# A change to a kernel

A Trainium2 kernel in raw Bass. Each change is traced through the code before it is run; then its result is given, and at the end why.

## The inputs

From the reference program:

~~~python
D_MODEL = 2048
BATCH = 1
SEQ = 256
DEPTH = 1
N_BRANCH = 4
MIX_W = D_MODEL // 4
POOL_GROUPS = 4
POOL_WINDOWS = (2, 4, 8, 16)
POOL_GC = MIX_W // POOL_GROUPS
POOL_OUT = D_MODEL // POOL_GROUPS
CONF_W = MIX_W
CONF_KERNEL = 31
SC_W = MIX_W
SC_KERNEL = 3
FN_GROUPS = 4
FN_GC = MIX_W // FN_GROUPS
OFF_A = 0
OFF_B = OFF_A + MIX_W
OFF_C = OFF_B + 2 * CONF_W
OFF_D = OFF_C + 3 * SC_W
OFF_G = OFF_D + MIX_W
N_IN = OFF_G + N_BRANCH * D_MODEL
N_GROUPS = 4
EXPERTS_PER_GROUP = 8
N_EXPERTS = N_GROUPS * EXPERTS_PER_GROUP
TOP_K = 2
D_EXPERT = D_MODEL // 4
EXPERT_BLOCK = 128
EPS = 1e-6
kernel_name = "hybrid_pool_conformer_shortconv_fnet_hmoe_adaln"
_drawn_inputs = setup_inputs
def setup_inputs(seed: int = 0) -> dict:
    key = jax.random.key(seed)
    ks = iter(jax.random.split(key, 32))
    L, D = DEPTH, D_MODEL
    def nrm(shape, scale):
        return jax.random.normal(next(ks), shape, jnp.float32) * scale
    return {
        "x": nrm((BATCH, SEQ, D), 1.0),
        "c": nrm((BATCH, D), 1.0),
        "ada_w": nrm((L, D, 6 * D), 0.5 * D ** -0.5),
        "ada_b": nrm((L, 6 * D), 0.01),
        "norm1_g": 1.0 + nrm((L, D), 0.02),
        "w_in": nrm((L, D, N_IN), D ** -0.5),
        "pool_w": nrm((L, POOL_GROUPS, POOL_GC, POOL_OUT), POOL_GC ** -0.5),
        "pool_scale": 1.0 + nrm((L, D), 0.02),
        "conf_dw_w": nrm((L, CONF_KERNEL, CONF_W), CONF_KERNEL ** -0.5),
        "conf_dw_b": nrm((L, CONF_W), 0.01),
        "conf_ln_g": 1.0 + nrm((L, CONF_W), 0.02),
        "conf_ln_b": nrm((L, CONF_W), 0.01),
        "conf_w_out": nrm((L, CONF_W, D), CONF_W ** -0.5),
        "sc_conv_w": nrm((L, SC_KERNEL, SC_W), SC_KERNEL ** -0.5),
        "sc_w_out": nrm((L, SC_W, D), SC_W ** -0.5),
        "fnet_w_out": nrm((L, MIX_W, D), MIX_W ** -0.5),
        "w_o": nrm((L, D, D), D ** -0.5),
        "norm2_g": 1.0 + nrm((L, D), 0.02),
        "rg_w": nrm((L, D, N_GROUPS), D ** -0.5),
        "rg_b": nrm((L, N_GROUPS), 0.01),
        "re_w": nrm((L, D, N_EXPERTS), D ** -0.5),
        "re_b": nrm((L, N_EXPERTS), 0.01),
        "exp_w1": nrm((L, N_EXPERTS, D, D_EXPERT), D ** -0.5),
        "exp_w3": nrm((L, N_EXPERTS, D, D_EXPERT), D ** -0.5),
        "exp_w2": nrm((L, N_EXPERTS, D_EXPERT, D), D_EXPERT ** -0.5),
        "final_g": 1.0 + nrm((D,), 0.02),
    }
def setup_inputs(seed=0):
    import zlib
    import numpy as np
    out = dict(_drawn_inputs(seed))
    spreads = {}
    factors = {'pool_scale': 16.62,
     'conf_dw_b': 8.0,
     'conf_ln_g': 21.099,
     'conf_ln_b': 34.809,
     'rg_b': 22.033,
     're_b': 30.777,
     'final_g': 7.459,
     'norm2_g': 4.314}
    for name, (base, spread) in spreads.items():
        noise = np.random.default_rng([zlib.crc32(name.encode()), seed]).standard_normal(out[name].shape)
        drawn = base * np.exp(spread * noise) if base else spread * noise
        out[name] = __import__('jax').numpy.asarray(drawn.astype(out[name].dtype))
    for name, factor in factors.items():
        out[name] = (out[name] * factor).astype(out[name].dtype)
    return out
~~~

## The kernel

This version passes the check below. Parts that the changes do not touch are left out, as marked.

~~~python
from contextlib import ExitStack
import concourse.bass as bass
from concourse import mybir
F32 = mybir.dt.float32
F32R = mybir.dt.float32r
BF16 = mybir.dt.bfloat16
I32 = mybir.dt.int32
ALU = mybir.AluOpType
ACT = mybir.ActivationFunctionType
AX_X = mybir.AxisListType.X
P = 128
D = 2048
S = 256
KT = D // P
TT = S // P
MIX = D // 4
MT = MIX // P
N_BRANCH = 4
GROUPS, PER_GROUP = 4, 8
NE = GROUPS * PER_GROUP
F = D // 4
FT = F // P
CONF_K, SC_K = 31, 3
EPS = 1e-6
POOL_WINDOWS = (2, 4, 8, 16)
OFF_A, OFF_B, OFF_C, OFF_D, OFF_G = 0, MIX, 3 * MIX, 6 * MIX, 7 * MIX
SLOT = 4096
N_SLOT = 7
W_SLOTS = 4
BW = 4
ADA_SLOTS = 2
ADA_FIRST = 4
NWIN = 64
MAXWIN = S // NWIN
PIECES = 16
RING2 = 4
PAIRS = S * 2
PADDED = PAIRS + NWIN
MAXPASS = NE + (PAIRS - 1) // (NWIN + 1)
NPT = MAXPASS + 1
C_N1, C_ADA, C_N2 = 0, 16, 112
C_PS, C_DWB, C_LNG, C_LNB, C_SCW = 128, 144, 148, 152, 156
C_DW = 168
N_COL = C_DW + CONF_K * MT
SH1, SC1, GT1, SH2, SC2, GT2 = range(6)
K_ID, K_ONE, K_TRI, K_IO8 = 0, 128, 256, 384
K_II, K_IDX, K_PASS = 400, 464, 465
N_KEEP = K_PASS + MAXPASS
N_MIXC = 1024 * 3 + 256
def build(nc, x, c, ada_w, ada_b, norm1_g, w_in, pool_w, pool_scale, conf_dw_w, conf_dw_b, conf_ln_g,
          conf_ln_b, branch_w, sc_conv_w, w_o, norm2_g, rg_w, rg_b, re_w, re_b, exp_w1, exp_w3,
          exp_w2, final_g, keep_consts, mix_consts, iota_const, out):
    with ExitStack() as ctx:
        def sb(name, shape, dt=F32):
            return ctx.enter_context(nc.sbuf_tensor(name, shape, dt))
        def sem(name):
            return ctx.enter_context(nc.semaphore(name))
# ... lines 58 to 60 left out
        r_b = sb("r_b", [P, KT * S])
        r_m = sb("r_m", [P, 4096 + 2048 + 2176 + 2048])
        r_c = sb("r_c", [P, N_MIXC])
        keep = sb("keep", [P, N_KEEP])
        col = sb("col", [P, N_COL])
        mod = sb("mod", [P, 6, KT])
        scale1 = sb("scale1", [P, KT])
        scale2 = sb("scale2", [P, KT])
        ccol = sb("ccol", [P, KT])
        stat = sb("stat", [P, 32])
        def slot(s):
            return ring[:, s, :]
# ... lines 73 to 89 left out
        YS = r_m[:, 0:KT * PADDED].rearrange("p (c j) -> p c j", c=KT)
        e0 = KT * PADDED
        rw = r_m[:, e0:e0 + KT * 36].rearrange("p (c n) -> p c n", c=KT)
        silu_sb = r_m[:, e0 + 576:e0 + 832]
        pool_c = r_c[:, 0:2048].rearrange("p (s q t) -> p s q t", s=TT, q=4)
        dftp = r_c[:, 2048:3072].rearrange("p (s n) -> p s n", s=TT)
        dftc = r_c[:, 3072:3328]
        def at(name, shape, dt, offset):
            return nc.alloc_sbuf_tensor_at(name, shape, dt, offset=base + offset)
        def chunk(s):
            return ring[:, s // 2, (s % 2) * 2048:(s % 2 + 1) * 2048]
        w_hi = at("w_hi", [P, 2, 1024], F32R, 65536)
        w_lo = at("w_lo", [P, 2, 1024], F32R, 73728)
        xe = at("xe", [P, KT, 2 * NWIN], F32R, 81920)
        xparts = at("xparts", [P, 3, TT, D], BF16, 90112)
        sel = r_c[:, 0:576].bitcast(BF16).rearrange("p (t j) -> p t j", t=TT)
        sel_e = r_c[:, 576:640].bitcast(BF16).rearrange("p (t n) -> p t n", t=TT)
        wT = r_c[:, 640:1664].rearrange("p (i t) -> p i t", i=4)
        hid = r_c[:, 1664:2176].rearrange("p (f n) -> p f n", f=FT)
        xs = r_c[:, 2176:3200].rearrange("p (c n) -> p c n", c=KT)
        h_sb = [r_b[:, 0:512], r_b[:, 512:1024]]
        selw = r_b[:, 1024:3072]
        fgrow = r_b[:, 2048:4096]
        squares = r_b[:, 0:2048]
        remain = r_b
        ii = keep[:, K_II:K_II + 64]
# ... lines 116 to 128 left out
        etab = sb("etab", [1, NPT], I32)
        otab = sb("otab", [1, NPT + 1], I32)
# ... lines 131 to 133 left out
        ps = ctx.enter_context(nc.psum_tensor("ps", [P, 8, 512], F32))
        def tiles(b, n=2):
            return ps[:, b:b + n, :].rearrange("p b (h t) -> p (b h) t", t=S)
# ... lines 137 to 187 left out
        selw_t = sem("selw_t")
        wT_ready = sem("wT_ready")
        w13_in = [sem(f"w13_in{i}") for i in range(RING2)]
        w2_in = [sem(f"w2_in{i}") for i in range(RING2)]
        hi_done = sem("hi_done")
        lo_done = sem("lo_done")
        piece_used = sem("piece_used")
        w2_used = sem("w2_used")
        sel_ready = sem("sel_ready")
        gathered = sem("gathered")
        xe_step = sem("xe_step")
        xs_ready = sem("xs_ready")
        xhi_done = sem("xhi_done")
        xe_ready = sem("xe_ready")
        h1_saved = sem("h1_saved")
        h3_saved = sem("h3_saved")
        t1_done = sem("t1_done")
        t3_done = sem("t3_done")
        silu_done = sem("silu_done")
        hid_ready = sem("hid_ready")
        ye_saved = sem("ye_saved")
# ... lines 209 to 230 left out
        e1_v = exp_w1.rearrange("e (k p) n -> e p k n", p=P)
        e3_v = exp_w3.rearrange("e (k p) n -> e p k n", p=P)
        e2_v = exp_w2.rearrange("e (k p) n -> e p k n", p=P)
        UNIT_COLS = [OFF_B + MIX, OFF_B, OFF_C + MIX, OFF_C + 2 * MIX, OFF_C, OFF_D, OFF_A]
        N_UNIT = len(UNIT_COLS)
# ... lines 236 to 238 left out
        UNITS = N_UNIT + 16
        def u_bank(n):
            return 4 * (n % 2)
        def y_bank(n):
            return 4 * (n % 2) + 2
        block = ctx.enter_context(nc.Block())
        @block.sync
        def _(sp):
            def load_ada(v, k, s, done):
                sp.dma_start(slot(s).rearrange("p (k n) -> p k n", k=2),
                             ada_v[:, 2 * k:2 * k + 2, bass.ds(v * D, D)]).then_inc(done, 16)
            def load_w(q, half, first):
                sp.dma_start(slot(q % W_SLOTS).rearrange("p (k n) -> p k n", k=8),
                             win_v[:, 8 * half:8 * half + 8, bass.ds(first, MIX)]
                             ).then_inc(w_in_sem[q % W_SLOTS], 16)
# ... lines 254 to 295 left out
                sp.wait_ge(w_used, WO0 + n - W_SLOTS + 1)
                sp.dma_start(slot((WO0 + n) % W_SLOTS).rearrange("p (k n) -> p k n", k=2),
                             wo_v[:, 2 * n:2 * n + 2, :]).then_inc(w_in_sem[(WO0 + n) % W_SLOTS], 16)
            def load_w13(e, c, p):
                src = (e1_v, e3_v)[c // 4][bass.ds(e, 1), :, 4 * (c % 4):4 * (c % 4) + 4, :]
                sp.dma_start(chunk(c % 4).rearrange("p (k n) -> p k n", k=4), src.rearrange("e p k n -> (e p) k n")
                             ).then_inc(w13_in[c % 4], 16)
            def load_w2(e, j):
                src = e2_v[bass.ds(e, 1), :, j, :]
                sp.dma_start(chunk(4 + j), src.rearrange("e p n -> (e p) n")).then_inc(w2_in[j], 16)
            for s in (2, 3, 0, 1):
                if s == 1:
                    sp.wait_ge(wo_done, 8)
                else:
                    sp.wait_ge(w_used, WO0 + 5 + (s - 2) % 4)
                for h in range(2):
                    if s < 2:
                        load_w13(0, 2 * s + h, 0)
                    else:
                        load_w2(0, 2 * (s - 2) + h)
            sp.wait_ge(table_ready, 1)
            n_pass = sp.value_load(ntab[0:1, 0:1], min_val=NE, max_val=MAXPASS)
            with sp.Fori(0, MAXPASS) as p:
                with sp.If(p < n_pass):
                    e = sp.value_load(etab[0:1, bass.ds(p, 1)], min_val=0, max_val=NE - 1)
                    with sp.If(p > 0):
                        for c in range(4):
                            sp.wait_ge(lo_done, 16 * p + 2 * c + 2)
                            load_w13(e, c, p)
                    for c in range(4, 8):
                        sp.wait_ge(lo_done, 16 * p + 2 * c + 2)
                        load_w13(e, c, p)
                    with sp.If(p > 0):
                        for j in range(4):
                            sp.wait_ge(w2_used, 4 * p + j + 1)
                            load_w2(e, j)
            sp.wait_ge(selw_t, 1)
            sp.dma_start(fgrow, final_g.rearrange("(o d) -> o d", o=1).broadcast_to([P, D])).then_inc(fg_in, 16)
            for t in range(TT):
                sp.wait_ge(fin_ready, t + 1)
# ... lines 336 to 338 left out
        def _(pool):
            pool.dma_start(r_c[:, :], mix_consts).then_inc(mixc_in, 16)
            flat = "p t d -> p (t d)"
            for i in range(2):
                pool.wait_ge(parts_act, i + 1)
                dst = remain[:, :] if i == 0 else xparts[:, 2, :, :].rearrange(flat)
                if i == 0:
                    pool.wait_ge(h2_t, 8)
                nc.gpsimd.tensor_tensor(dst, r_b[:, :], xparts[:, i, :, :].rearrange(flat),
                                        ALU.subtract).then_inc(parts_sub, 1)
        @block.tensor
        def _(pe):
# ... lines 351 to 366 left out
            def sum_ada(n, bank):
                pe.wait_ge(acc_step, 16 * (n + 1))
                for k in range(KT):
                    last = mm(ps[:, bank, k:k + 1], acc[:, k * P:(k + 1) * P], ones[:, 0:1], start=True, stop=True)
                last.then_inc(summed, 1)
# ... lines 372 to 389 left out
            def unit_N(n, loaded):
                for half in range(2):
                    q = (2 * n + half) % W_SLOTS
                    pe.wait_ge(w_in_sem[q], loaded)
                    w = slot(q).rearrange("p (k n) -> p k n", k=8)
                    for kk in range(8):
                        k = 8 * half + kk
                        for t in range(TT):
                            last = mm(ps[:, u_bank(n) + t, :], hT[:, k, t * P:(t + 1) * P], w[:, kk, :],
                                      start=(k == 0), stop=(k == KT - 1))
                    last.then_inc(w_used, 1)
# ... lines 401 to 435 left out
            def gate_y(n, kts, lhs, rhs):
                y = tiles(y_bank(n))
                for f in range(4):
                    for k in range(kts):
                        last = mm(y[:, f, :], lhs(k, f), rhs(k), start=(k == 0), stop=(k == kts - 1))
                return last
# ... lines 442 to 532 left out
            mm(ps[0:32, 2, 0:P], mall[:, 0, :], ones, start=True, stop=False)
            mm(ps[0:32, 2, 0:P], mall[:, 1, :], ones, start=False, stop=True).then_inc(pos_done, 1)
            pe.wait_ge(cnt_ready, 1)
            mm(ps[:, 3, 0:32], ct[:, 0, :], tri[0:32, 0:32], start=True, stop=True)
            mm(ps[0:32, 3, 32:33], tri[0:32, 0:32], ct[:, 0, 0:1], start=True, stop=True)
            mm(ps[0:32, 3, 33:34], tri[0:32, 0:32], ct[:, 1, 0:1], start=True, stop=True).then_inc(start_done, 1)
            pe.wait_ge(pass_hot, 1)
            mm(ps[0:1, 2, 0:MAXPASS], keep[0:32, K_IDX:K_IDX + 1], eh[:, 0, :], start=True, stop=True)
            mm(ps[0:1, 2, 64:64 + MAXPASS], ones[0:32, 0:1], eh[:, 1, :], start=True, stop=True)
            mm(ps[0:1, 2, 128:129], ones[0:32, 0:1], ct[:, 1, 0:1], start=True, stop=True).then_inc(pass_done, 1)
            gat = ps[:, 0:2, :].rearrange("p b (c n) -> p (b c) n", n=NWIN)
            ye = ps[:, 4:8, :].rearrange("p b (c n) -> p (b c) n", n=P)
            def gather():
                for k in range(KT):
                    for t in range(TT):
                        for i in range(3):
                            last = mm(gat[:, k, :], xparts[:, i, t, k * P:(k + 1) * P], sel_e[:, t, :],
                                      start=(t == 0 and i == 0), stop=(t == TT - 1 and i == 2))
                last.then_inc(gathered, 1)
            def turn(m):
                pe.wait_ge((h1_saved, h3_saved)[m], p + 1)
                for f in range(FT):
                    last = mm(ps[:, 2 + m, f * NWIN:(f + 1) * NWIN], h_sb[m][:, f * P:(f + 1) * P], ii,
                              start=True, stop=True)
                last.then_inc((t1_done, t3_done)[m], 1)
            pe.sem_inc(piece_used, 2)
            pe.sem_inc(w2_used, 4)
            pe.wait_ge(sel_ready, 1)
            pe.wait_ge(parts_sub, 2)
            gather()
            pe.wait_ge(selw_ready, 1)
            for i in range(4):
                for t in range(TT):
                    last = nc.tensor.transpose(tiles(4)[:, i, t * P:(t + 1) * P],
                                               selw[:, t * PAIRS + i * P:t * PAIRS + (i + 1) * P], ident)
            last.then_inc(selw_t, 1)
            pe.wait_ge(wT_ready, 1)
            n_pass = pe.value_load(ntab[0:1, 0:1], min_val=NE, max_val=MAXPASS)
            with pe.Fori(0, MAXPASS) as p:
                with pe.If(p < n_pass):
                    pe.wait_ge(xe_ready, p + 1)
                    for i in range(PIECES):
                        pe.wait_ge(lo_done, 16 * p + i + 1 + 8)
                        for kk in range(2):
                            k = 2 * (i % 8) + kk
                            for part in (w_hi, w_lo):
                                last = mm(ps[:, 2 + i // 8, :], xe[:, k, :], part[:, i % 2, kk * F:(kk + 1) * F],
                                          start=(k == 0 and part is w_hi), stop=(k == KT - 1 and part is w_lo))
                        last.then_inc(piece_used, 1)
                        if i == 11:
                            turn(0)
                    pe.wait_ge(sel_ready, p + 2)
                    gather()
                    turn(1)
                    pe.wait_ge(hid_ready, p + 1)
                    for j in range(4):
                        pe.wait_ge(w2_in[j], 16 * p + 16)
                        for m in range(KT):
                            last = mm(ye[:, m, :], chunk(4 + j)[:, m * P:(m + 1) * P], hid[:, j, :],
                                      start=(j == 0 and m % 4 == 0), stop=(j == FT - 1), skip_group_check=True)
                        last.then_inc(w2_used, 1)
            for i in range(4):
                b = 4 * (i % 2)
                if i == 0:
# ... lines 597 to 617 left out
        def _(act):
            A = nc.scalar.activation
# ... lines 620 to 633 left out
            for dst, src in small:
                act.dma_start(dst, src).then_inc(const_in, 16)
            act.wait_ge(x_loaded, 16)
            for t in range(TT):
# ... lines 638 to 642 left out
            for t in range(TT):
                A(x_in[:, t, :], x_in[:, t, :], ACT.Copy, scale=stat[:, 2 + t:3 + t]).then_inc(xn_ready, 1)
            for b in range(8):
                act.wait_ge(xT_done, b + 1)
                A(r_h[:, b * 512:(b + 1) * 512], ps[:, b, :], ACT.Copy).then_inc(xT_saved, 1)
            act.wait_ge(mod_ready, 2)
            act.wait_ge(xT_saved, 8)
# ... lines 650 to 656 left out
            act.wait_ge(unit_saved, 2)
            A(tmp[0], ps[:, 0:2, :], ACT.Copy).then_inc(unit_saved, 1)
            act.wait_ge(conv_done, 2)
            act.wait_ge(sc_done, 1)
# ... lines 661 to 668 left out
            act.wait_ge(unit_saved, 5)
            A(tmp[0], ps[:, 4:6, :], ACT.Copy).then_inc(unit_saved, 1)
            act.wait_ge(w_used, 2 * (7))
            A(tmp[1], ps[:, 0:2, :], ACT.Copy).then_inc(unit_saved, 1)
            for q in range(4):
                act.wait_ge(dft_done, q + 1)
                act.wait_ge(ln_sum, 2)
                A(pq[:, q, :], ps[:, (2, 3, 6, 7)[q], :], ACT.Copy).then_inc(dft_saved, 1)
            act.wait_ge(pool_done, 1)
            A(r_b[:, 0:1024], ps[:, 0:2, :], ACT.Copy).then_inc(pool_ready, 1)
            def gate(done, n, y_before):
                act.wait_ge(w_used, 2 * (done))
                act.wait_ge(y_saved, y_before)
                A(tmp[n % 2], ps[:, u_bank(n):u_bank(n) + 2, :], ACT.Sigmoid).then_inc(unit_saved, 1)
            for j in range(4):
                gate(N_UNIT + j + 1, N_UNIT + j, max(j - 1, 0))
                if j == 0:
                    act.wait_ge(dft_done, 5)
                    A(r_b[:, 3072:4096], ps[:, 2:4, :], ACT.Copy).then_inc(dft_saved, 1)
            with act.Fori(1, N_BRANCH) as g:
                for j in range(4):
                    gate(N_UNIT + j + 1 + 4 * g, N_UNIT + j, 4 * g + j - 1)
            act.wait_ge(row_done, 1)
            act.wait_ge(y_saved, 16)
            A(gt1row, ps[:, 4:8, :], ACT.Copy).then_inc(row_saved, 1)
            for t in range(TT):
                act.wait_ge(x1_ready, 4 * t + 4)
                act.wait_ge(sq_done, 2 + t)
                A(junk, x1[:, t, :], ACT.Square, accum_out=stat[:, 4 + t:5 + t]).then_inc(sq_done, 1)
            for t in range(TT):
# ... lines 699 to 701 left out
                act.wait_ge(root_done, 3 + t)
                A(xn2[:, t, :], x1[:, t, :], ACT.Copy, scale=stat[:, 6 + t:7 + t]).then_inc(xn2_ready, 1)
            act.wait_ge(xn2_ready, 2)
            act.wait_ge(x1_ready, 8)
            A(xparts[:, 0, :, :], xn2, ACT.Copy).then_inc(parts_act, 1)
            for b in range(0, 8, 2):
                act.wait_ge(h2_t, b + 1)
                for k in (2 * b, 2 * b + 1):
                    A(h2T[:, k, :], tiles(b, 1)[:, k % 2, :], ACT.Identity, bias=mod[:, SH2, k:k + 1],
                      scale=scale2[:, k:k + 1]).then_inc(h2_ready, 1)
            act.wait_ge(r_ask, 1)
            A(r8[:, :, 1, 0:4], r8[:, :, 0, 0:4], ACT.Exp).then_inc(r_exp, 1)
            act.wait_ge(r_ask, 2)
            A(rs[:, 8, :], rs[:, 7, :], ACT.Exp).then_inc(r_exp, 1)
            act.wait_ge(parts_sub, 1)
            A(xparts[:, 1, :, :].rearrange("p t d -> p (t d)"), remain[:, :], ACT.Copy).then_inc(parts_act, 1)
            act.wait_ge(table_ready, 1)
            A(sel_e, sel[:, :, 0:NWIN], ACT.Copy).then_inc(sel_ready, 1)
            act.wait_ge(xs_ready, 1)
            A(xe[:, :, 0:NWIN], xs, ACT.Copy).then_inc(xhi_done, 1)
            act.wait_ge(selw_t, 1)
            A(wT[:, :, :], tiles(4), ACT.Copy).then_inc(wT_ready, 1)
            n_pass = act.value_load(ntab[0:1, 0:1], min_val=NE, max_val=MAXPASS)
            with act.Fori(0, MAXPASS) as p:
                with act.If(p < n_pass):
                    off = act.value_load(otab[0:1, bass.ds(p + 2, 1)], min_val=0, max_val=PAIRS)
                    act.wait_ge(gathered, p + 1)
                    A(sel_e, sel[:, :, bass.ds(off, NWIN)], ACT.Copy).then_inc(sel_ready, 1)
                    for i in range(PIECES):
                        if i == 10:
                            act.wait_ge(piece_used, 16 * p + 8 + 2)
                            A(h_sb[0], ps[:, 2, :], ACT.Copy).then_inc(h1_saved, 1)
                        if i == 14:
                            act.wait_ge(t1_done, p + 1)
                            A(silu_sb, ps[:, 2, 0:FT * NWIN], ACT.Silu).then_inc(silu_done, 1)
                        if i % 2 == 0:
                            act.wait_ge(w13_in[i // 2 % 4], 32 * p + 16 * (i // 8) + 16)
                        act.wait_ge(piece_used, 16 * p + i + 1)
                        A(w_hi[:, i % 2, :], chunk(i // 2 % 4)[:, (i % 2) * 1024:(i % 2 + 1) * 1024], ACT.Copy
                          ).then_inc(hi_done, 1)
                    act.wait_ge(xs_ready, p + 2)
                    A(xe[:, :, 0:NWIN], xs, ACT.Copy).then_inc(xhi_done, 1)
            yn = ring[:, 0:2, :].rearrange("p s (i d) -> p (s i) d", d=D)
            for i in range(4):
                b = 4 * (i % 2)
                act.wait_ge(yT_done, i + 1)
                A(yn[:, i, 0:1024], ps[:, b:b + 2, :], ACT.Copy).then_inc(yT_savedA, 1)
            for t in range(TT):
                for n in range(4):
# ... lines 751 to 758 left out
        def _(v):
            V = nc.vector
            steps = [0]
            def step(ins):
                steps[0] += 1
                ins.then_inc(chain_v, 1)
                v.wait_ge(chain_v, steps[0])
# ... lines 766 to 771 left out
            V.reciprocal(stat[:, 2:4], stat[:, 2:4]).then_inc(inv_ready, 1)
            def ada_chunk(s, k, first):
                w = slot(s).rearrange("p (k n) -> p k n", k=2)
                for i in range(2):
                    kk = 2 * k + i
                    if kk == 0:
                        ins = V.tensor_scalar(acc, w[:, i, :], ccol[:, kk:kk + 1], None, ALU.mult)
                    else:
                        ins = V.scalar_tensor_tensor(out=acc, in0=w[:, i, :], scalar=ccol[:, kk:kk + 1], in1=acc,
                                                     op0=ALU.mult, op1=ALU.add)
                    yield ins
# ... lines 783 to 795 left out
            V.scalar_tensor_tensor(out=scale1[:, :], in0=mod[:, SC1, :], scalar=1.0, in1=col[:, C_N1:C_N1 + KT],
                                   op0=ALU.add, op1=ALU.mult).then_inc(cols_ready, 1)
            V.memset(r_m[:, 6144:6144 + MT * (S + CONF_K - 1) + MT * (S + SC_K - 1)], 0.0).then_inc(cols_ready, 1)
            v.wait_ge(cols_ready, 4)
            v.wait_ge(w_used, 2 * (2))
# ... lines 801 to 841 left out
            V.tensor_tensor(brT[:, 1, :, :], brT[:, 1, :, :], mrow.unsqueeze(1).broadcast_to([P, MT, S]),
                            ALU.subtract).then_inc(conv_done, 1)
            v.wait_ge(w_used, 2 * (5))
            V.tensor_tensor(brT[:, 2, :, :], tiles(0), z, ALU.mult).then_inc(unit_saved, 1)
# ... lines 846 to 852 left out
            def ada_two(i, j):
                for k in (2 * j, 2 * j + 1):
                    if k == 0:
                        v.wait_ge(summed, 2 + i)
                    v.wait_ge(ada2_in[k % 2], 16 * (k // 2 + 1) + 64 * i)
                    for a, ins in enumerate(ada_chunk(5 + k % 2, k, k == 0)):
                        ins.then_inc(acc_step, 1)
                        v.wait_ge(acc_step, 2 * ADA0 + 2 * k + a + 1 + 16 * i)
# ... lines 861 to 908 left out
            for b in range(1, 8, 2):
                v.wait_ge(h2_t, b + 1)
                for k in (2 * b, 2 * b + 1):
                    V.tensor_scalar(h2T[:, k, :], tiles(b, 1)[:, k % 2, :], scale2[:, k:k + 1], mod[:, SH2, k:k + 1],
                                    ALU.mult, ALU.add).then_inc(h2_ready, 1)
            def b8(ap, n):
                return ap.unsqueeze(2).broadcast_to([P, TT, n])
            def first_of(out_hot, key, least, n):
                step(V.scalar_tensor_tensor(out=key, in0=key, scalar=-float(PER_GROUP), in1=io8[:, :, 0:n],
                                            op0=ALU.mult, op1=ALU.add))
                step(V.tensor_reduce(least, key, AX_X, ALU.min))
                step(V.tensor_tensor(out_hot, key, b8(least, n), ALU.is_equal))
            v.wait_ge(logit_done, 1)
            step(V.tensor_copy(lg[:, :, :], ps[:, 0, 0:72].rearrange("p (t n) -> p t n", t=TT)))
            step(V.tensor_reduce(rs[:, 0, :], lg[:, :, 0:4], AX_X, ALU.max))
            V.tensor_tensor(r8[:, :, 0, 0:4], lg[:, :, 0:4], b8(rs[:, 0, :], 4), ALU.subtract).then_inc(r_ask, 1)
            ghot = r8[:, :, 2, 0:4]
            step(V.tensor_tensor(ghot, lg[:, :, 0:4], b8(rs[:, 0, :], 4), ALU.is_equal))
# ... lines 927 to 1012 left out
                step(V.tensor_scalar(sw2, iota, rs[:, 14, t:t + 1], rs[:, 12, t:t + 1], ALU.is_equal, ALU.mult))
                step(V.tensor_tensor(sw, sw, sw2, ALU.add))
            v.sem_inc(selw_ready, 1)
            gat = ps[:, 0:2, :].rearrange("p b (c n) -> p (b c) n", n=NWIN)
            ye = ps[:, 4:8, :].rearrange("p b (c n) -> p (b c) n", n=P)[:, :, 0:NWIN]
            def wide(ap):
                return ap.unsqueeze(2).broadcast_to([P, KT, NWIN])
            def tokens(n):
                v.wait_ge(gathered, n)
                V.tensor_tensor(xs, gat, wide(scale2[:, :]), ALU.mult).then_inc(xe_step, 1)
                v.wait_ge(xe_step, n)
                V.tensor_tensor(xs, xs, wide(mod[:, SH2, :]), ALU.add).then_inc(xs_ready, 1)
                v.wait_ge(xhi_done, n)
                V.tensor_tensor(xe[:, :, NWIN:2 * NWIN], xs, xe[:, :, 0:NWIN].bitcast(F32), ALU.subtract
                                ).then_inc(xe_ready, 1)
            def save_output(off):
                V.tensor_tensor(YS[:, :, bass.ds(off, NWIN)], ye, wide(mod[:, GT2, :]), ALU.mult).then_inc(ye_saved, 1)
            v.wait_ge(h2_ready, 16)
            step(V.memset(hid, 0.0))
            v.sem_inc(lo_done, 8)
            tokens(1)
            n_pass = v.value_load(ntab[0:1, 0:1], min_val=NE, max_val=MAXPASS)
            with v.Fori(0, MAXPASS) as p:
                with v.If(p < n_pass):
                    for i in range(PIECES):
                        if i == 2:
                            with v.If(p > 0):
                                off = v.value_load(otab[0:1, bass.ds(p, 1)], min_val=0, max_val=PAIRS)
                                v.wait_ge(w2_used, 4 * p + 4)
                                save_output(off)
                        v.wait_ge(hi_done, 16 * p + i + 1)
                        V.tensor_tensor(w_lo[:, i % 2, :], chunk(i // 2 % 4)[:, (i % 2) * 1024:(i % 2 + 1) * 1024],
                                        w_hi[:, i % 2, :].bitcast(F32), ALU.subtract).then_inc(lo_done, 1)
                    v.wait_ge(piece_used, 16 * p + 16 + 2)
                    V.tensor_copy(h_sb[1], ps[:, 3, :]).then_inc(h3_saved, 1)
                    v.wait_ge(silu_done, p + 1)
                    v.wait_ge(t3_done, p + 1)
                    V.tensor_tensor(hid[:, :, 0:NWIN], silu_sb.rearrange("p (f n) -> p f n", f=FT),
                                    ps[:, 3, 0:FT * NWIN].rearrange("p (f n) -> p f n", f=FT), ALU.mult
                                    ).then_inc(hid_ready, 1)
                    tokens(p + 2)
            last_off = v.value_load(otab[0:1, bass.ds(n_pass, 1)], min_val=0, max_val=PAIRS)
            v.wait_ge(w2_used, 4 * n_pass + 4)
            save_output(last_off)
            v.wait_ge(ye_saved, n_pass)
            v.sem_inc(yT_savedV, 1)
            yn = ring[:, 0:2, :].rearrange("p s (i d) -> p (s i) d", d=D)
            for i in range(4):
# ... lines 1061 to 1078 left out
def constants():
# ... lines 1080 to 1085 left out
    keep[:, 384:400] = np.tile(np.arange(8), 2)
# ... lines 1087 to 1103 left out
    iota = np.tile(np.arange(512, dtype=np.float32), (P, 1))
    return keep, np.ascontiguousarray(mix), iota
_INS = ["x", "c", "ada_w", "ada_b", "norm1_g", "w_in", "pool_w", "pool_scale", "conf_dw_w", "conf_dw_b", "conf_ln_g",
        "conf_ln_b", "branch_w", "sc_conv_w", "w_o", "norm2_g", "rg_w", "rg_b", "re_w", "re_b", "exp_w1", "exp_w3",
        "exp_w2", "final_g"]
def kernel(**inputs):
# ... lines 1110 to 1117 left out
    for name in _INS:
# ... lines 1119 to 1123 left out
        args.append(nc.dram_tensor(f"in_{name}", a.shape, _mybir.dt.from_np(a.dtype), kind="ExternalInput").ap())
    for name, a in zip(("keep_consts", "mix_consts", "iota_const"), constants()):
        arrays[f"in_{name}"] = a
        args.append(nc.dram_tensor(f"in_{name}", a.shape, _mybir.dt.from_np(a.dtype), kind="ExternalInput").ap())
    args.append(nc.dram_tensor("out_0", (S, D), F32, kind="ExternalOutput").ap())
# ... lines 1129 to 1132 left out
~~~

## The check

Each version is built for the chip and then run in the instruction-level simulator with its race detector on. The run must end, and the outputs must be finite and agree with the reference within bounds. A version can fail by a data race, a semaphore race, a deadlock, NaN or inf, wrong values, a read of memory that it has not written, or a refusal by the build. The simulator fills memory that was never written with NaN and refuses most reads of bytes that still belong to an earlier tile.

## Change 1, to the kernel above

~~~diff
--- before.py
+++ after.py
@@ -32,7 +32,9 @@
 ADA_FIRST = 4
 NWIN = 64
 MAXWIN = S // NWIN
-PIECES = 16
+PIECES = KT
+HALF = KT // 2
+ST2 = 3
 RING2 = 4
 PAIRS = S * 2
 PADDED = PAIRS + NWIN
@@ -98,16 +100,18 @@
             return nc.alloc_sbuf_tensor_at(name, shape, dt, offset=base + offset)
         def chunk(s):
             return ring[:, s // 2, (s % 2) * 2048:(s % 2 + 1) * 2048]
-        w_hi = at("w_hi", [P, 2, 1024], F32R, 65536)
-        w_lo = at("w_lo", [P, 2, 1024], F32R, 73728)
+        hi_a, lo_a = at("hi_a", [P, 2, 1024], F32R, 65536), at("lo_a", [P, 2, 1024], F32R, 73728)
+        hi_b, lo_b = at("hi_b", [P, 2, 1024], F32R, 131072), at("lo_b", [P, 2, 1024], F32R, 139264)
+        w_hi = [hi_a[:, 0, :], hi_a[:, 1, :], hi_b[:, 0, :], hi_b[:, 1, :]]
+        w_lo = [lo_a[:, 0, :], lo_a[:, 1, :], lo_b[:, 0, :], lo_b[:, 1, :]]
         xe = at("xe", [P, KT, 2 * NWIN], F32R, 81920)
         xparts = at("xparts", [P, 3, TT, D], BF16, 90112)
         sel = r_c[:, 0:576].bitcast(BF16).rearrange("p (t j) -> p t j", t=TT)
         sel_e = r_c[:, 576:640].bitcast(BF16).rearrange("p (t n) -> p t n", t=TT)
         wT = r_c[:, 640:1664].rearrange("p (i t) -> p i t", i=4)
         hid = r_c[:, 1664:2176].rearrange("p (f n) -> p f n", f=FT)
-        xs = r_c[:, 2176:3200].rearrange("p (c n) -> p c n", c=KT)
-        h_sb = [r_b[:, 0:512], r_b[:, 512:1024]]
+        xs = r_c[:, 2176:2688].rearrange("p (c n) -> p c n", c=HALF)
+        h_sb = [r_m[:, e0:e0 + 512], r_c[:, 2688:3200]]
         selw = r_b[:, 1024:3072]
         fgrow = r_b[:, 2048:4096]
         squares = r_b[:, 0:2048]
@@ -296,13 +300,15 @@
                 sp.wait_ge(w_used, WO0 + n - W_SLOTS + 1)
                 sp.dma_start(slot((WO0 + n) % W_SLOTS).rearrange("p (k n) -> p k n", k=2),
                              wo_v[:, 2 * n:2 * n + 2, :]).then_inc(w_in_sem[(WO0 + n) % W_SLOTS], 16)
-            def load_w13(e, c, p):
-                src = (e1_v, e3_v)[c // 4][bass.ds(e, 1), :, 4 * (c % 4):4 * (c % 4) + 4, :]
-                sp.dma_start(chunk(c % 4).rearrange("p (k n) -> p k n", k=4), src.rearrange("e p k n -> (e p) k n")
-                             ).then_inc(w13_in[c % 4], 16)
-            def load_w2(e, j):
-                src = e2_v[bass.ds(e, 1), :, j, :]
-                sp.dma_start(chunk(4 + j), src.rearrange("e p n -> (e p) n")).then_inc(w2_in[j], 16)
+            def load_w13(e, c):
+                for m, w in enumerate((e1_v, e3_v)):
+                    sp.dma_start(chunk(c % 4)[:, m * 1024:(m + 1) * 1024].rearrange("p (k n) -> p k n", k=2),
+                                 w[bass.ds(e, 1), :, 2 * c:2 * c + 2, :].rearrange("e p k n -> (e p) k n")
+                                 ).then_inc(w13_in[c % 4], 16)
+            def load_w2(e, q):
+                sp.dma_start(chunk(4 + q).rearrange("p (f n) -> p f n", f=FT),
+                             e2_v[bass.ds(e, 1), :, :, q * MIX:(q + 1) * MIX].rearrange("e p f n -> (e p) f n")
+                             ).then_inc(w2_in[q], 16)
             for s in (2, 3, 0, 1):
                 if s == 1:
                     sp.wait_ge(wo_done, 8)
@@ -310,26 +316,30 @@
                     sp.wait_ge(w_used, WO0 + 5 + (s - 2) % 4)
                 for h in range(2):
                     if s < 2:
-                        load_w13(0, 2 * s + h, 0)
+                        load_w13(0, 2 * s + h)
                     else:
                         load_w2(0, 2 * (s - 2) + h)
             sp.wait_ge(table_ready, 1)
             n_pass = sp.value_load(ntab[0:1, 0:1], min_val=NE, max_val=MAXPASS)
-            with sp.Fori(0, MAXPASS) as p:
+            for c in range(4, 8):
+                sp.wait_ge(lo_done, 2 * c + 2)
+                load_w13(0, c)
+            with sp.Fori(1, MAXPASS) as p:
                 with sp.If(p < n_pass):
+                    before = sp.value_load(etab[0:1, bass.ds(p - 1, 1)], min_val=0, max_val=NE - 1)
                     e = sp.value_load(etab[0:1, bass.ds(p, 1)], min_val=0, max_val=NE - 1)
-                    with sp.If(p > 0):
-                        for c in range(4):
-                            sp.wait_ge(lo_done, 16 * p + 2 * c + 2)
-                            load_w13(e, c, p)
-                    for c in range(4, 8):
+                    for c in range(8):
+                        if c % 2 == 0:
+                            with sp.If(p > 1):
+                                sp.wait_ge(w2_used, 4 * p + c // 2 + 1)
+                                load_w2(before, c // 2)
                         sp.wait_ge(lo_done, 16 * p + 2 * c + 2)
-                        load_w13(e, c, p)
-                    with sp.If(p > 0):
-                        for j in range(4):
-                            sp.wait_ge(w2_used, 4 * p + j + 1)
-                            load_w2(e, j)
-            sp.wait_ge(selw_t, 1)
+                        load_w13(e, c)
+            last_e = sp.value_load(etab[0:1, bass.ds(n_pass - 1, 1)], min_val=0, max_val=NE - 1)
+            for q in range(4):
+                sp.wait_ge(w2_used, 4 * n_pass + q + 1)
+                load_w2(last_e, q)
+            sp.wait_ge(piece_used, 16 * n_pass + 4)
             sp.dma_start(fgrow, final_g.rearrange("(o d) -> o d", o=1).broadcast_to([P, D])).then_inc(fg_in, 16)
             for t in range(TT):
                 sp.wait_ge(fin_ready, t + 1)
@@ -540,26 +550,57 @@
             mm(ps[0:1, 2, 0:MAXPASS], keep[0:32, K_IDX:K_IDX + 1], eh[:, 0, :], start=True, stop=True)
             mm(ps[0:1, 2, 64:64 + MAXPASS], ones[0:32, 0:1], eh[:, 1, :], start=True, stop=True)
             mm(ps[0:1, 2, 128:129], ones[0:32, 0:1], ct[:, 1, 0:1], start=True, stop=True).then_inc(pass_done, 1)
-            gat = ps[:, 0:2, :].rearrange("p b (c n) -> p (b c) n", n=NWIN)
+            gat = ps[:, 0, :].rearrange("p (c n) -> p c n", n=NWIN)
             ye = ps[:, 4:8, :].rearrange("p b (c n) -> p (b c) n", n=P)
-            def gather():
-                for k in range(KT):
+            def gather(half):
+                for kk in range(HALF):
+                    k = half * HALF + kk
                     for t in range(TT):
                         for i in range(3):
-                            last = mm(gat[:, k, :], xparts[:, i, t, k * P:(k + 1) * P], sel_e[:, t, :],
+                            last = mm(gat[:, kk, :], xparts[:, i, t, k * P:(k + 1) * P], sel_e[:, t, :],
                                       start=(t == 0 and i == 0), stop=(t == TT - 1 and i == 2))
                 last.then_inc(gathered, 1)
-            def turn(m):
-                pe.wait_ge((h1_saved, h3_saved)[m], p + 1)
-                for f in range(FT):
-                    last = mm(ps[:, 2 + m, f * NWIN:(f + 1) * NWIN], h_sb[m][:, f * P:(f + 1) * P], ii,
-                              start=True, stop=True)
-                last.then_inc((t1_done, t3_done)[m], 1)
-            pe.sem_inc(piece_used, 2)
-            pe.sem_inc(w2_used, 4)
+            def turn(p):
+                for m in range(2):
+                    pe.wait_ge((h1_saved, h3_saved)[m], p)
+                    for f in range(FT):
+                        o = (m * FT + f) * NWIN
+                        last = mm(ps[:, 1, o:o + NWIN], h_sb[m][:, f * P:(f + 1) * P], ii, start=True, stop=True)
+                    last.then_inc((t1_done, t3_done)[m], 1)
+            def second(p, first, end):
+                for m in range(first, end):
+                    q = m // 4
+                    if m == 0:
+                        pe.wait_ge(hid_ready, p)
+                    if m % 4 == 0:
+                        pe.wait_ge(w2_in[q], 16 * p)
+                    for f in range(FT):
+                        last = mm(ye[:, m, :], chunk(4 + q)[:, f * MIX + (m % 4) * P:f * MIX + (m % 4 + 1) * P],
+                                  hid[:, f, :], start=(f == 0), stop=(f == FT - 1))
+                    if m % 4 == 3:
+                        last.then_inc(w2_used, 1)
+            def first(p, with_second):
+                for i in range(PIECES):
+                    if i % HALF == 0:
+                        pe.wait_ge(xe_ready, 2 * p + i // HALF + 1)
+                    pe.wait_ge(lo_done, 16 * p + i + 1 + 8)
+                    for m in range(2):
+                        for part in (w_hi, w_lo):
+                            last = mm(ps[:, 2 + m, :], xe[:, i, :], part[i % 4][:, m * F:(m + 1) * F],
+                                      start=(i == 0 and part is w_hi), stop=(i == KT - 1 and part is w_lo))
+                    last.then_inc(piece_used, 1)
+                    if with_second and i >= ST2:
+                        second(p, (i - ST2) * KT // (PIECES - ST2), (i - ST2 + 1) * KT // (PIECES - ST2))
+                    if i == HALF:
+                        pe.wait_ge(sel_ready, p + 2)
+                        gather(0)
+            pe.sem_inc(piece_used, 4)
+            pe.sem_inc(w2_used, 8)
             pe.wait_ge(sel_ready, 1)
             pe.wait_ge(parts_sub, 2)
-            gather()
+            gather(0)
+            pe.wait_ge(xs_ready, 1)
+            gather(1)
             pe.wait_ge(selw_ready, 1)
             for i in range(4):
                 for t in range(TT):
@@ -568,29 +609,15 @@
             last.then_inc(selw_t, 1)
             pe.wait_ge(wT_ready, 1)
             n_pass = pe.value_load(ntab[0:1, 0:1], min_val=NE, max_val=MAXPASS)
-            with pe.Fori(0, MAXPASS) as p:
+            first(0, False)
+            with pe.Fori(1, MAXPASS) as p:
                 with pe.If(p < n_pass):
-                    pe.wait_ge(xe_ready, p + 1)
-                    for i in range(PIECES):
-                        pe.wait_ge(lo_done, 16 * p + i + 1 + 8)
-                        for kk in range(2):
-                            k = 2 * (i % 8) + kk
-                            for part in (w_hi, w_lo):
-                                last = mm(ps[:, 2 + i // 8, :], xe[:, k, :], part[:, i % 2, kk * F:(kk + 1) * F],
-                                          start=(k == 0 and part is w_hi), stop=(k == KT - 1 and part is w_lo))
-                        last.then_inc(piece_used, 1)
-                        if i == 11:
-                            turn(0)
-                    pe.wait_ge(sel_ready, p + 2)
-                    gather()
-                    turn(1)
-                    pe.wait_ge(hid_ready, p + 1)
-                    for j in range(4):
-                        pe.wait_ge(w2_in[j], 16 * p + 16)
-                        for m in range(KT):
-                            last = mm(ye[:, m, :], chunk(4 + j)[:, m * P:(m + 1) * P], hid[:, j, :],
-                                      start=(j == 0 and m % 4 == 0), stop=(j == FT - 1), skip_group_check=True)
-                        last.then_inc(w2_used, 1)
+                    pe.wait_ge(xs_ready, 2 * p + 1)
+                    gather(1)
+                    turn(p)
+                    first(p, True)
+            turn(n_pass)
+            second(n_pass, 0, KT)
             for i in range(4):
                 b = 4 * (i % 2)
                 if i == 0:
@@ -717,30 +744,45 @@
             A(xparts[:, 1, :, :].rearrange("p t d -> p (t d)"), remain[:, :], ACT.Copy).then_inc(parts_act, 1)
             act.wait_ge(table_ready, 1)
             A(sel_e, sel[:, :, 0:NWIN], ACT.Copy).then_inc(sel_ready, 1)
-            act.wait_ge(xs_ready, 1)
-            A(xe[:, :, 0:NWIN], xs, ACT.Copy).then_inc(xhi_done, 1)
+            for half in range(2):
+                act.wait_ge(xs_ready, half + 1)
+                A(xe[:, half * HALF:(half + 1) * HALF, 0:NWIN], xs, ACT.Copy).then_inc(xhi_done, 1)
             act.wait_ge(selw_t, 1)
             A(wT[:, :, :], tiles(4), ACT.Copy).then_inc(wT_ready, 1)
+            def xe_high(p, half):
+                act.wait_ge(xs_ready, 2 * p + half + 1)
+                A(xe[:, half * HALF:(half + 1) * HALF, 0:NWIN], xs, ACT.Copy).then_inc(xhi_done, 1)
+            def select(p):
+                off = act.value_load(otab[0:1, bass.ds(p + 2, 1)], min_val=0, max_val=PAIRS)
+                act.wait_ge(gathered, 2 * p + 2)
+                A(sel_e, sel[:, :, bass.ds(off, NWIN)], ACT.Copy).then_inc(sel_ready, 1)
+            def silu(p):
+                act.wait_ge(t1_done, p)
+                A(silu_sb, ps[:, 1, 0:FT * NWIN], ACT.Silu).then_inc(silu_done, 1)
+            def pieces(p, later):
+                for i in range(PIECES):
+                    if i % 2 == 0:
+                        act.wait_ge(w13_in[i // 2 % 4], 64 * p + 32 * (i // 8) + 32)
+                    act.wait_ge(piece_used, 16 * p + i + 1)
+                    A(w_hi[i % 4].rearrange("p (m n) -> p m n", m=2),
+                      chunk(i // 2 % 4).rearrange("p (m k n) -> p m k n", m=2, k=2)[:, :, i % 2, :], ACT.Copy
+                      ).then_inc(hi_done, 1)
+                    if later and i == 1:
+                        silu(p)
+                    if later and i == 2:
+                        xe_high(p, 1)
+                        select(p)
+                    if i == 13:
+                        xe_high(p + 1, 0)
+                act.wait_ge(piece_used, 16 * p + 16 + 4)
+                A(h_sb[0], ps[:, 2, :], ACT.Copy).then_inc(h1_saved, 1)
             n_pass = act.value_load(ntab[0:1, 0:1], min_val=NE, max_val=MAXPASS)
-            with act.Fori(0, MAXPASS) as p:
+            select(0)
+            pieces(0, False)
+            with act.Fori(1, MAXPASS) as p:
                 with act.If(p < n_pass):
-                    off = act.value_load(otab[0:1, bass.ds(p + 2, 1)], min_val=0, max_val=PAIRS)
-                    act.wait_ge(gathered, p + 1)
-                    A(sel_e, sel[:, :, bass.ds(off, NWIN)], ACT.Copy).then_inc(sel_ready, 1)
-                    for i in range(PIECES):
-                        if i == 10:
-                            act.wait_ge(piece_used, 16 * p + 8 + 2)
-                            A(h_sb[0], ps[:, 2, :], ACT.Copy).then_inc(h1_saved, 1)
-                        if i == 14:
-                            act.wait_ge(t1_done, p + 1)
-                            A(silu_sb, ps[:, 2, 0:FT * NWIN], ACT.Silu).then_inc(silu_done, 1)
-                        if i % 2 == 0:
-                            act.wait_ge(w13_in[i // 2 % 4], 32 * p + 16 * (i // 8) + 16)
-                        act.wait_ge(piece_used, 16 * p + i + 1)
-                        A(w_hi[:, i % 2, :], chunk(i // 2 % 4)[:, (i % 2) * 1024:(i % 2 + 1) * 1024], ACT.Copy
-                          ).then_inc(hi_done, 1)
-                    act.wait_ge(xs_ready, p + 2)
-                    A(xe[:, :, 0:NWIN], xs, ACT.Copy).then_inc(xhi_done, 1)
+                    pieces(p, True)
+            silu(n_pass)
             yn = ring[:, 0:2, :].rearrange("p s (i d) -> p (s i) d", d=D)
             for i in range(4):
                 b = 4 * (i % 2)
@@ -1013,48 +1055,76 @@
                 step(V.tensor_scalar(sw2, iota, rs[:, 14, t:t + 1], rs[:, 12, t:t + 1], ALU.is_equal, ALU.mult))
                 step(V.tensor_tensor(sw, sw, sw2, ALU.add))
             v.sem_inc(selw_ready, 1)
-            gat = ps[:, 0:2, :].rearrange("p b (c n) -> p (b c) n", n=NWIN)
+            gat = ps[:, 0, :].rearrange("p (c n) -> p c n", n=NWIN)
             ye = ps[:, 4:8, :].rearrange("p b (c n) -> p (b c) n", n=P)[:, :, 0:NWIN]
-            def wide(ap):
-                return ap.unsqueeze(2).broadcast_to([P, KT, NWIN])
-            def tokens(n):
-                v.wait_ge(gathered, n)
-                V.tensor_tensor(xs, gat, wide(scale2[:, :]), ALU.mult).then_inc(xe_step, 1)
-                v.wait_ge(xe_step, n)
-                V.tensor_tensor(xs, xs, wide(mod[:, SH2, :]), ALU.add).then_inc(xs_ready, 1)
-                v.wait_ge(xhi_done, n)
-                V.tensor_tensor(xe[:, :, NWIN:2 * NWIN], xs, xe[:, :, 0:NWIN].bitcast(F32), ALU.subtract
+            def wide(ap, n):
+                return ap.unsqueeze(2).broadcast_to([P, n, NWIN])
+            def xs_made(p, half):
+                ks = slice(half * HALF, (half + 1) * HALF)
+                v.wait_ge(gathered, 2 * p + half + 1)
+                if not (isinstance(p, int) and 2 * p + half == 0):
+                    v.wait_ge(xe_ready, 2 * p + half)
+                V.tensor_tensor(xs, gat, wide(scale2[:, ks], HALF), ALU.mult).then_inc(xe_step, 1)
+                v.wait_ge(xe_step, 2 * p + half + 1)
+                V.tensor_tensor(xs, xs, wide(mod[:, SH2, ks], HALF), ALU.add).then_inc(xs_ready, 1)
+            def xe_low(p, half):
+                ks = slice(half * HALF, (half + 1) * HALF)
+                v.wait_ge(xhi_done, 2 * p + half + 1)
+                V.tensor_tensor(xe[:, ks, NWIN:2 * NWIN], xs, xe[:, ks, 0:NWIN].bitcast(F32), ALU.subtract
                                 ).then_inc(xe_ready, 1)
-            def save_output(off):
-                V.tensor_tensor(YS[:, :, bass.ds(off, NWIN)], ye, wide(mod[:, GT2, :]), ALU.mult).then_inc(ye_saved, 1)
+            def save_output(p, off, q):
+                v.wait_ge(w2_used, 4 * p + q + 5)
+                V.tensor_tensor(YS[:, 4 * q:4 * q + 4, bass.ds(off, NWIN)], ye[:, 4 * q:4 * q + 4, :],
+                                wide(mod[:, GT2, 4 * q:4 * q + 4], 4), ALU.mult).then_inc(ye_saved, 1)
+            def hidden(p):
+                v.wait_ge(silu_done, p)
+                v.wait_ge(t3_done, p)
+                V.tensor_tensor(hid[:, :, 0:NWIN], silu_sb.rearrange("p (f n) -> p f n", f=FT),
+                                ps[:, 1, FT * NWIN:2 * FT * NWIN].rearrange("p (f n) -> p f n", f=FT), ALU.mult
+                                ).then_inc(hid_ready, 1)
+            def pieces(p, off):
+                for i in range(PIECES):
+                    v.wait_ge(hi_done, 16 * p + i + 1)
+                    V.tensor_tensor(w_lo[i % 4].rearrange("p (m n) -> p m n", m=2),
+                                    chunk(i // 2 % 4).rearrange("p (m k n) -> p m k n", m=2, k=2)[:, :, i % 2, :],
+                                    w_hi[i % 4].bitcast(F32).rearrange("p (m n) -> p m n", m=2), ALU.subtract
+                                    ).then_inc(lo_done, 1)
+                    if off is not None:
+                        if i == 1:
+                            xs_made(p, 1)
+                            hidden(p)
+                        if i == 2:
+                            xe_low(p, 1)
+                        if i == 11:
+                            save_output(p, off, 0)
+                        if i == 14:
+                            save_output(p, off, 1)
+                    if i == 12:
+                        xs_made(p + 1, 0)
+                    if i == 13:
+                        xe_low(p + 1, 0)
+                if off is not None:
+                    save_output(p, off, 2)
+                v.wait_ge(piece_used, 16 * p + 16 + 4)
+                V.tensor_copy(h_sb[1], ps[:, 3, :]).then_inc(h3_saved, 1)
+                if off is not None:
+                    save_output(p, off, 3)
             v.wait_ge(h2_ready, 16)
             step(V.memset(hid, 0.0))
             v.sem_inc(lo_done, 8)
-            tokens(1)
+            for half in range(2):
+                xs_made(0, half)
+                xe_low(0, half)
             n_pass = v.value_load(ntab[0:1, 0:1], min_val=NE, max_val=MAXPASS)
-            with v.Fori(0, MAXPASS) as p:
+            pieces(0, None)
+            with v.Fori(1, MAXPASS) as p:
                 with v.If(p < n_pass):
-                    for i in range(PIECES):
-                        if i == 2:
-                            with v.If(p > 0):
-                                off = v.value_load(otab[0:1, bass.ds(p, 1)], min_val=0, max_val=PAIRS)
-                                v.wait_ge(w2_used, 4 * p + 4)
-                                save_output(off)
-                        v.wait_ge(hi_done, 16 * p + i + 1)
-                        V.tensor_tensor(w_lo[:, i % 2, :], chunk(i // 2 % 4)[:, (i % 2) * 1024:(i % 2 + 1) * 1024],
-                                        w_hi[:, i % 2, :].bitcast(F32), ALU.subtract).then_inc(lo_done, 1)
-                    v.wait_ge(piece_used, 16 * p + 16 + 2)
-                    V.tensor_copy(h_sb[1], ps[:, 3, :]).then_inc(h3_saved, 1)
-                    v.wait_ge(silu_done, p + 1)
-                    v.wait_ge(t3_done, p + 1)
-                    V.tensor_tensor(hid[:, :, 0:NWIN], silu_sb.rearrange("p (f n) -> p f n", f=FT),
-                                    ps[:, 3, 0:FT * NWIN].rearrange("p (f n) -> p f n", f=FT), ALU.mult
-                                    ).then_inc(hid_ready, 1)
-                    tokens(p + 2)
+                    pieces(p, v.value_load(otab[0:1, bass.ds(p, 1)], min_val=0, max_val=PAIRS))
+            hidden(n_pass)
             last_off = v.value_load(otab[0:1, bass.ds(n_pass, 1)], min_val=0, max_val=PAIRS)
-            v.wait_ge(w2_used, 4 * n_pass + 4)
-            save_output(last_off)
-            v.wait_ge(ye_saved, n_pass)
+            for q in range(4):
+                save_output(n_pass, last_off, q)
+            v.wait_ge(ye_saved, 4 * n_pass)
             v.sem_inc(yT_savedV, 1)
             yn = ring[:, 0:2, :].rearrange("p s (i d) -> p (s i) d", d=D)
             for i in range(4):
~~~

### Trace

1. The diff, hunk by hunk.
 - Constants: `PIECES = KT` (still 16), `HALF = 8`, `ST2 = 3`.
 - SBUF views: `hi_b`/`lo_b` at 131072/139264 make four-deep `w_hi`/`w_lo`; `xs` halves; `h_sb` moves to `r_m[e0:e0+512]` and `r_c[2688:3200]`.
 - SP: `load_w13` issues two DMAs per chunk, `load_w2` loads column quarters, and w2 of pass p-1 loads during pass p.
 - PE: `gather(half)` in bank 0, `turn(p)` in bank 1, `first` in banks 2 and 3, `second` in banks 4 to 7; seeds are `piece_used` 4 and `w2_used` 8.
 - ACT: `xe_high`, `select`, `silu`, `pieces`.
 - DVE: `xs_made`, `xe_low`, `save_output` by quarter, `hidden`, `pieces`.

2. Space. Seven 16384-byte slots give 114688 bytes, and `xparts` ends there (90112+24576). The declarations between the ring and `r_b` are left out. If `r_h` (16384 bytes, judging by its 8x512 use) follows the ring, 131072 is the start of `r_b`. The moved `fgrow` wait agrees: `piece_used` 16*n_pass+4 is the full count, so the load into `r_b[2048:4096]` follows the last piece read. `selw` also lies there; ACT passes `wait_ge(selw_t, 1)` before any piece, and DVE writes lows only after `hi_done`. That order holds.

3. Moved `h_sb`. `e0` = 16*576 = 9216; columns 9216..9727 lie over the spent `rw`, below `silu_sb` at 9792. `xs` now ends at 2688, so the second buffer is disjoint. Each is written in full by a copy before `turn` reads it.

4. Weights. Chunk c holds (m, k, n) = 2x2x512 and loads k = 2c, 2c+1 for both matrices; piece i reads `[:, :, i % 2, :]`, which is k=i. Each fill adds 32: pieces 0..7 wait 64p+32 and pieces 8..15 wait 64p+64. Two DMAs share a semaphore, but only their full total is waited on, and the next refill follows consumption. SP waits `16 * p + 2 * c + 2`: for c=0, p=1 that is 18 = 8+10, piece 9 of pass 0, the last reader of that chunk. For c=4, p=1 it is 26 = 8+16+2, piece 1 of pass 1. The counts agree.

5. Four piece buffers. Does the reuse wait cover the old reader? Piece n waits `piece_used` n+1 with seed 4, so n-3 pieces (0..n-4) are done. Piece n-4 used the same index, because 16 divides by 4.

6. w2. `second(p)` brings `w2_used` to 8+4(p-1)+q+1 = 4p+q+5. SP at p waits 4p+q+1, which is `second(p-1)` quarter q. At p=2, q=0 this is 9 = 8+1. Loads of quarter q reach p by `second(p)`, matching `16 * p`. After the loop, `last_e` waits 4*n_pass+q+1 and supplies the n_pass-th load. The quarter layout (f, 512) matches the stationary slice in `second`.

7. Token halves. `gathered` is 2p+half+1. In the prologue PE waits `xs_ready` 1 before overwriting bank 0. In `first` at i=8, `xe_ready` 2p+2 precedes `gather(0)`, so DVE has read the second half of `gat`. `xs` is rewritten after the previous `xe_ready`, which itself followed `xhi_done`.

8. Does `xe_high(p, 1)` overwrite a half still being read? At i=2 ACT has only waited 16p+3, which leaves piece 15 of pass p-1 open. The end of the previous `pieces` waited 16(p-1)+16+4 = 16p+4, all 16p pieces, so it is covered. At i=13 ACT has waited 16p+14, so pieces 0..9 of this pass are finished and half 0 is free.

9. Progress in pass 1. PE: `xs_ready` 3 comes from DVE at i=12 of pass 0, then gather, then turn on `h1_saved` 1 and `h3_saved` 1. ACT at i=1 waits `t1_done` 1; DVE at i=1 waits `gathered` 4, `silu_done` 1, `t3_done` 1. PE at i=3 needs `hid_ready` 1, already reachable. DVE's quarter 0 at i=11 needs `w2_used` 9, which PE gives at i=6 (end = 4*16//13 = 4). Quarter 1 arrives at i=9 and quarter 2 at i=12. From pass 2 on (`p > 1`), SP loads quarter 3 before c=6, after lows through piece 3 only. The last pass leaves `turn`, `silu`, `hidden`, `second` outside the loops with matching counts. `ye_saved` totals 4*n_pass. No cycle appears.

10. Output banks. `ye` groups 4q..4q+3 fill exactly bank 4+q, and `save_output` quarter q waits for all four. PE is then in the next bank. The next `second` waits `hid_ready`, and that DVE instruction follows all four saves in its FIFO queue. The f loop is innermost, so each accumulation group completes before the next one's start clears the bank.

11. Bank 1. `turn` writes `ps[:, 1, o:o + NWIN]` with `o = (m * FT + f) * NWIN`: m=0 fills columns 0..255, m=1 columns 256..511. One bank is 512 fp32, so both halves share bank 1 and all four quadrants. After m=0 comes `last.then_inc((t1_done, t3_done)[m], 1)`, and PE proceeds to m=1, held only by `h3_saved`.

12. What holds ACT back from reading bank 1 during m=1? `silu` waits `t1_done` p and then runs `A(silu_sb, ps[:, 1, 0:FT * NWIN], ACT.Silu)`. Its earlier waits, `w13_in` and `piece_used` 16p+2, depend on earlier pieces and loads. None follows `t3_done`. PE in m=1 does not wait for `silu_done`. For p=1, once `t1_done` is 1 ACT may read columns 0..255 while PE writes columns 256..511 with four fp32 matmuls. ACT can well be parked at that wait, since PE performs 48 gather matmuls before the turn. The columns are disjoint, but the Trainium skill's PSUM page says a TensorE write against a ScalarE read in one bank and quadrant collides even at disjoint columns; it must be guarded by bank. The earlier version used `ps[:, 2 + m, ...]`, two banks.

13. Other bank-1 accesses. `hidden` waits both `silu_done` and `t3_done`, so DVE meets neither engine. The next turn follows `h1_saved` and `h3_saved`, which come after those reads. The unordered pair is m=1 writes against `silu`, in every turn including `turn(n_pass)`.

14. Weighing. Counts, layouts and buffer reuse agree, so wrong values and deadlock look unlikely. The fault met first is the bank 1 conflict in pass 1, between the second half of `turn(1)` and `silu(1)`. The remaining doubt is whether a detector that compares bytes would accept disjoint columns. The forecast is a data race by PSUM bank conflict.

Verdict before the run: it fails with a data race (chance of passing: 23 in 100).

### Result

The version failed with a data race.

~~~text
PsumBankConflict: PSUM bank conflict (core 0): Activation READ(ps) and the earlier PE WRITE(ps) both use PSUM bank 1, partitions 0-31, and nothing orders them: the earlier instruction is PE instruction #2261 and engine Activation is only synchronized with PE instructions through #2257.
Prior Instruction I-2432 :  PE Matmult out=[dt.float32@ps_set+960:[[4096, 128], [1, 64]]] in=[dt.float32@keep_set+400:[[504, 128], [1, 64]], dt.float32@r_c_set+3072:[[3328, 128], [1, 128]]] start_tensor_calc=True stop_tensor_calc=True tile_size=(128, 128) tile_position=(0, 0)  update:S[t3_done]++1
Current Instruction I-3149 : ACT Activation wait:S[t1_done]>=R[Activation_Activation___fori_3126_i_snap_3129] out=[dt.float32@r_m_set+9792:[[10368, 128], [1, 256]]] in=[dt.float32@ps_set+512:[[4096, 128], [1, 256]], 0, 1, 0] func=ActivationFunctionType.Silu  update:S[silu_done]++1
~~~

## Trying a fix

Step 12 found this: PE #2261 is the m=1 matmul that updates `t3_done`, while `silu` orders ACT only through #2257, the `t1_done` matmul, both in bank 1. `silu` must wait for the whole turn; its one wait serves every pass and the tail.

~~~diff
--- before.py
+++ after.py
@@ -758,5 +758,5 @@
                 A(sel_e, sel[:, :, bass.ds(off, NWIN)], ACT.Copy).then_inc(sel_ready, 1)
             def silu(p):
-                act.wait_ge(t1_done, p)
+                act.wait_ge(t3_done, p)
                 A(silu_sb, ps[:, 1, 0:FT * NWIN], ACT.Silu).then_inc(silu_done, 1)
             def pieces(p, later):
~~~

The fourth m=1 matmul raises `t3_done` to p after all eight bank 1 writes, so the read in `silu` follows them. No cycle arises: `h3_saved` p comes from the end of the previous DVE `pieces`, before `hidden`. The next turn follows `hid_ready`, and thus `silu_done`. `t1_done` is left without a waiter, which is harmless. The remaining risk is a second fault that this early stop hid, in left-out space declarations or the tail. Chance of passing: 82 in 100.

The patched version passed the check.

The pass confirms that the later wait removes the reported conflict in the simulator; the patched version was not run on a chip. The patch cures the fault with one of the two orders that would keep the accesses apart while both halves share bank 1. The sentence before the run that `silu` must wait for the whole turn is too strict: PE could instead wait for `silu_done` p before the m=1 matmuls. It gives up the overlap of `silu` with the m=1 matmuls. `t1_done` is left without a waiter, and the `t3_done` wait in `hidden` now repeats an order that `silu_done` already gives.

## Why change 1 failed

The deciding rule is that PSUM accesses by two engines are kept apart by bank and quadrant, not by column. It is stated on the Trainium skill's PSUM page, and the check applies it too. Before change 1 the two turns wrote `ps[:, 2 + m, ...]`, so ACT read bank 2 while PE could fill bank 3.

A chip would be harmed when the accesses overlap: that page reports an error and mostly wrong read data for such collisions.

The trace in hindsight. Steps 11 and 12 decided it: one bank for both halves, and `silu` released after the first. Step 13 named the unordered pair correctly.

Step 9's index and value hold: at i=6 the end is (6-3+1)*16//13 = 64//13 = 4. The quarters at i=9 (112//13 = 8) and i=12 (160//13 = 12) also hold.

Step 2 rested on a guess about left-out declarations, that 131072 is the start of `r_b`. The failing run settles step 14's doubt: the detector objects to disjoint columns of one bank. The patched version's pass supports the remaining counts in the simulator.

To carry over. When a change packs two matmul results with separate completion semaphores into one PSUM bank and the same 32-partition quadrant, check that a ScalarE or VectorE read of the first is ordered against the writes of the second, either after them or before them, even if the columns are disjoint.
